# A change to a kernel

A Trainium2 kernel in raw Bass. Each change is traced through the code before it is run; then its result is given, and at the end why.

## The inputs

From the reference program:

~~~python
D_MODEL = 1024
BATCH = 1
SEQ = 256
DEPTH = 2
HEAD_DIM = 64
H_MLA = 8
H_MOBA = 8
MLA_WIDTH = H_MLA * HEAD_DIM
MOBA_WIDTH = H_MOBA * HEAD_DIM
D_MIX = MLA_WIDTH + MOBA_WIDTH
Q_LORA = 256
KV_LORA = 128
NOPE_DIM = 64
ROPE_DIM = 32
V_DIM = HEAD_DIM
QK_DIM = NOPE_DIM + ROPE_DIM
ROPE_THETA = 10000.0
MOBA_BLOCK = 256
MOBA_TOPK = 3
Q_BLOCK = 128
MOBA_Q_CHUNK = 64
N_BUCKETS = 32
REL_MAX_DIST = 4096
EPS = 1e-6
IN_SPLITS = (Q_LORA, KV_LORA, ROPE_DIM, MLA_WIDTH, MOBA_WIDTH, MOBA_WIDTH, MOBA_WIDTH, MOBA_WIDTH)
IN_OFFSETS = (Q_LORA,
              Q_LORA + KV_LORA,
              Q_LORA + KV_LORA + ROPE_DIM,
              Q_LORA + KV_LORA + ROPE_DIM + MLA_WIDTH,
              Q_LORA + KV_LORA + ROPE_DIM + MLA_WIDTH + MOBA_WIDTH,
              Q_LORA + KV_LORA + ROPE_DIM + MLA_WIDTH + 2 * MOBA_WIDTH,
              Q_LORA + KV_LORA + ROPE_DIM + MLA_WIDTH + 3 * MOBA_WIDTH)
GRID_W = 64
BLOCK = 128
NA_HEADS = 8
NA_ROW_K = 8
NA_COL_K = 16
def setup_inputs(seed=0):
    out = dict(first_inputs(seed))
    for name, value in second_inputs(seed + 1).items():
        if name != "x":
            out[name + "_2"] = value
    return out
def setup_inputs(seed=0):
    import zlib
    import numpy as np
    out = dict(_drawn_inputs(seed))
    spreads = {}
    factors = {'norm_g': 4.2,
     'b_ada': 2.977,
     'mla_q_norm_g': 8.0,
     'mla_kv_norm_g': 3.878,
     'mla_q_g': 8.0,
     'mla_k_g': 8.0,
     'moba_q_g': 8.0,
     'moba_k_g': 8.0,
     'sw_sink_2': 21.624,
     'ffn2_post_g_2': 9.765,
     'ffn1_pre_g_2': 6.285,
     'ffn1_post_g_2': 8.0,
     'mix_pre_g_2': 2.815,
     'diff_lambda_k1_2': 7.085,
     'diff_subln_g_2': 4.478,
     'b_gate_2': 5.745,
     'mix_post_g_2': 4.425}
    for name, (base, spread) in spreads.items():
        noise = np.random.default_rng([zlib.crc32(name.encode()), seed]).standard_normal(out[name].shape)
        drawn = base * np.exp(spread * noise) if base else spread * noise
        out[name] = __import__('jax').numpy.asarray(drawn.astype(out[name].dtype))
    for name, factor in factors.items():
        out[name] = (out[name] * factor).astype(out[name].dtype)
    return out
~~~

## The kernel

This version passes the check below. Parts that the changes do not touch are left out, as marked.

~~~python
from collections import deque
from contextlib import ExitStack
import numpy as np
import concourse.bass as bass
from concourse import mybir
F = mybir.dt.float32
R = mybir.dt.float32r
I32 = mybir.dt.int32
ALU = mybir.AluOpType
ACT = mybir.ActivationFunctionType
AX = mybir.AxisListType.X
DM = 1024
NL = 2
EPS = 1e-6
NEG = -1e30
D_FF = 2816
NRAW = 6
NW = 5
AHEAD = 3
STAG = 3
NSTAT = 896
C_ID, C_CAUS, C_SW, C_NA, C_COS, C_SIN, C_INV, C_ZERO, C_ONE, C_OH = (
    0, 128, 384, 768, 832, 960, 1088, 1104, 1360, 1488)
C_END = C_OH + 512
# ... lines 25 to 59 left out
    def up(self, kind, *what):
        self.count[kind] = self.value[(kind, *what)] = self.count.get(kind, 0) + 1
        return self.sem(kind), 1
    def landed(self, kind, *what):
        self.count[kind] = self.value[(kind, *what)] = self.count.get(kind, 0) + 16
        return self.sem(kind), 16
    def at(self, kind, *what):
        return self.sem(kind), self.value[(kind, *what)] if self.known else 1
# ... lines 68 to 70 left out
    def then_inc(self, *a):
        return self
# ... lines 73 to 79 left out
    def wait_ge(self, sem, value):
        if self.seen.get(sem.name, 0) < value:
            self.seen[sem.name] = value
            self.e.wait_ge(sem, value)
# ... lines 84 to 92 left out
        first = self.todo[0]
# ... lines 94 to 99 left out
        old, m = deque(self.todo), self.left
# ... lines 101 to 126 left out
    def get(self):
        self.n += 1
        return self.items[(self.n - 1) % len(self.items)]
class Stream:
    def __init__(self, plan, ahead):
        self.plan, self.ahead, self.taken, self.next, self.freed = plan, ahead, 0, 0, 0
    def lead(self, n):
        self.next += n
        return range(self.next - n, self.next)
# ... lines 136 to 158 left out
    tail = min(tail, len(chunks) - head)
# ... lines 160 to 173 left out
def build(nc, d, out, ctx):
    def sb(name, shape, dt=F, where=ctx):
        return where.enter_context(nc.sbuf_tensor(name, shape, dt))
    sig = Signals(lambda name: ctx.enter_context(nc.semaphore(name)))
    up, at, landed = sig.up, sig.at, sig.landed
    banks = [ctx.enter_context(nc.psum_tensor(f"pb{i}", [128, 512], F))[:, :] for i in range(8)]
    raw = [sb(f"raw{i}", [128, 1024]) for i in range(NRAW)]
    wh = [sb(f"wh{i}", [128, 1024], R) for i in range(NW)]
    wl = [sb(f"wl{i}", [128, 1024], R) for i in range(NW)]
    xt_h, xt_l = sb("xt_h", [128, 8, 256], R), sb("xt_l", [128, 8, 256], R)
    h = sb("h", [128, 2, DM])
    cst = sb("cst", [128, C_OH])
    rows = sb("rows", [128, 128])
    cols = sb("cols", [128, 128])
    bc = sb("bc", [128, 1440])
    st = sb("st", [128, NSTAT])
    scratch = nc.dram_tensor("bias_scratch", (8, 512), F, kind="Internal").ap()
    b1 = ExitStack()
    th1 = [sb(f"th{i}", [128, 512], F, b1) for i in range(2)]
    z0 = sb("z0", [128, 2, 416], F, b1)
    mq = sb("mq", [128, 2, 768], F, b1)
    mkv = sb("mkv", [128, 2, 1024], F, b1)
# ... lines 196 to 203 left out
    mod = sb("mod", [128, 2, 32], F, b1)
    pb1 = [sb(f"pb_{i}", [128, 512], F, b1) for i in range(3)]
    pt1 = [sb(f"pt_{i}", [128, 512], F, b1) for i in range(2)]
    acc = [sb(f"acc{i}", [128, 512], F, b1) for i in range(2)]
    rope = sb("rope", [128, 2, 64], F, b1)
    ang = sb("ang", [128, 8, 32], F, b1)
    posi = sb("posi", [128, 2], I32, b1)
    krg = sb("krg", [128, 2, 64], F, b1)
    dg = sb("dg", [128, 512], F, b1)
    relb = sb("relb", [32, 8], F, b1)
    cg, gp = sb("cg", [128, 8], F, b1), sb("gp", [128, 4], F, b1)
    ac = [sb(f"ac{l}", [128, 8], F, b1) for l in range(NL)]
    gate = mk[:, :, :].rearrange("p a b -> p (a b)")[:, 0:DM]
    xtmp = [dg[:, 0:256], dg[:, 256:512]]
    xn = ob
    gv = sg[:, :, :].rearrange("p t (h u) -> p (t h) u", u=256)
    b1.close()
    b2 = ExitStack()
    ctx.enter_context(b2)
    th2 = [sb(f"ti{i}", [128, 512], F, b2) for i in range(3)]
    ring = [sb(f"ring{i}", [128, DM], F, b2) for i in range(2)]
# ... lines 225 to 242 left out
    pb2 = [sb(f"p2_{i}", [128, 512], F, mx) for i in range(3)]
# ... lines 244 to 248 left out
    XT, XC, BIG, XB = (xt_h, xt_l), (xc_h, xc_l), (big_h, big_l), (xb_h, xb_l)
    row_of, rows_in, n_rows = {}, [], 0
# ... lines 251 to 255 left out
    bc_of, bc_in, n_bc = {}, [], 0
# ... lines 257 to 268 left out
    def stat(n, *name):
        if name not in stat_of:
            stat_of[name] = stat_of.get("next", 0)
            stat_of["next"] = stat_of[name] + n
            assert stat_of["next"] <= NSTAT, stat_of["next"]
        return st[:, stat_of[name]:stat_of[name] + n]
    ident = cst[:, C_ID:C_ID + 128]
    caus = cst[:, C_CAUS:C_CAUS + 256]
    halves = cols[:, 126:127]
# ... lines 278 to 290 stand in the diff
            return {"q": qt[half(hh), hh // 2, t * 128:t * 128 + 128], "k": kt[half(hh), hh // 2, 0:nk], "nk": nk,
                    "bias": mbias[:, hh, 128 - 128 * t:256], "nscale": -0.125, "dv": 64, "o": hh, "si": hh,
                    "v": lambda k: qkv[:, k, 1024 + hh * 64:1024 + hh * 64 + 64]}
        return f
# ... lines 295 to 334 left out
    def pe(e):
# ... lines 336 to 339 left out
        turn_no, pair_no, c_no, w_no = [0], [0], [0], [0]
        def mm(o, a, b, start, stop):
            return e.matmul(o, a, b, start=start, stop=stop)
# ... lines 343 to 345 left out
        def open_bank(i, read_by):
            if i in full:
                w.wait_ge(*at(*full[i]))
            full[i] = read_by
            return banks[i]
        def rot(*read_by):
            turn_no[0] += 1
            return open_bank(4 + (turn_no[0] - 1) % 3, read_by)
# ... lines 354 to 361 left out
        def gemm(g, x, k0, key, src, n0, n, by, head=1, tail=1, between=None, mid=None):
# ... lines 363 to 366 left out
            for gi, group in enumerate(groups(nk, n, head, tail)):
                taken = [take(wv[:, c0:c0 + kk, n0:n0 + n], kk, n, ("mm", g, 1) if c0 + kk == nk else None)
                         for c0, kk in group]
                for t in range(2):
                    o = banks[first_bank + t][:, 0:n]
                    for (c0, kk), (c, hi, lo) in zip(group, taken):
                        for k in range(kk):
                            kx, final = k0 + c0 + k, c0 + k == nk - 1
                            xh, xl = (v[:, kx, t * 128:t * 128 + 128] for v in x)
                            if c0 + k == 0:
                                open_bank(first_bank + t, (by, g, t))
                            w.wait_ge(*at("xh", *key(t, kx)))
# ... lines 379 to 382 left out
                            w.wait_ge(*at("xl", *key(t, kx)))
                            last = mm(o, xl, hi[:, k, :], False, final)
                            if final:
                                last.then_inc(*up("mm", g, t))
                            elif t == 1 and k == kk - 1:
                                last.then_inc(*up("w", c))
                    if gi == 0 and t == 0 and between:
                        between()
                if mid and gi == 1:
                    mid()
                for _ in taken:
                    side.fill()
                    later.fill()
# ... lines 396 to 402 stand in the diff
                            w.wait_ge(*at(*k))
                        last = tr(b[:, j * 256 + t * 128:j * 256 + t * 128 + 128], src(c + j, t))
                last.then_inc(*up("tr", s, c))
        def to_xt_rows(s, src, t, ready, m):
            for c in range(0, 8, m):
                if c < 6:
                    b = rot("xl", s, t, c + m - 1)
                else:
                    b = open_bank(7, ("xl", s, t, c + m - 1))
                for j in range(m):
                    for k in ready(c + j):
                        w.wait_ge(*at(*k))
                    last = tr(b[:, j * 128:j * 128 + 128], src(c + j))
                last.then_inc(*up("tr", s, t, c))
        def turn_heads(s, src, nblk, width, ready):
            for j in range(0, nblk, 2):
                m = min(2, nblk - j)
                b = rot("qk", s, j)
                for i in range(m):
                    for t in range(2):
                        for k in ready(t):
                            w.wait_ge(*at(*k))
                        last = tr(b[0:width, i * 256 + t * 128:i * 256 + t * 128 + 128], src(j + i, t))
                last.then_inc(*up("tr", s, j))
        def attention(name, l, ready, vready):
            line = UNITS[name, l]
            a = (name, l)
            for k in range(NU + 3):
                if 2 <= k <= NU + 1:
# ... lines 432 to 441 left out
                    for j in range(nj):
                        for c in range(nk // 128):
                            last = tr(b[:, j * 256 + c * 128:j * 256 + c * 128 + 128],
                                      p[:, j * 256 + c * 128:j * 256 + c * 128 + 128])
                    last.then_inc(*up("pt", *a, u))
                if k < NU:
# ... lines 448 to 451 left out
                    for j, u in enumerate(line[k][1]):
                        last = mm(b[:, j * 256:j * 256 + u["nk"]], u["q"], u["k"], True, True)
                    last.then_inc(*up("sc", *a, k))
                if k >= 3:
# ... lines 456 to 463 left out
                    for j in range(1 if name == "diff" else 2):
                        u = pr[j]
                        for c in range(u["nk"] // 128):
                            last = mm(banks[7][:, u["o"] * u["dv"]:u["o"] * u["dv"] + u["dv"]],
                                      pt[:, j * 256 + c * 128:j * 256 + c * 128 + 128], u["v"](c), c == 0,
                                      c == u["nk"] // 128 - 1)
                    last.then_inc(*up("pv", *a, i))
                yield
        def ada(tiles):
            for i, (l, j) in enumerate(tiles):
# ... lines 474 to 480 stand in the diff
                        turn_row(*tiles[i - 1])
                        yield
            if tiles:
                turn_row(*tiles[-1])
                yield
        def turn_row(l, j):
            if j >= 4:
                return
# ... lines 489 to 514 stand in the diff
                return ("c", l), kx
            later.add(ada(side_tiles[l, 0]), 5 * len(side_tiles[l, 0]))
            later.over(26)
            gemm(("z", l), XT, 0, xkey, win, 0, 416, "eva")
            if l == 0:
                b = rot("relb8")
                w.wait_ge(*at("rel"))
                w.wait_ge(*at("oh"))
                mm(b[0:8, :], relb[:, :], mq[0:32, 0, 0:512], True, True).then_inc(*up("relmm"))
# ... lines 524 to 661 left out
    def act(e):
        w = Waits(e)
        side, later = Side(), Side()
        stream = Stream(plan, AHEAD + 1)
# ... lines 666 to 668 left out
        def rot():
            turn_no[0] += 1
            return banks[4 + (turn_no[0] - 1) % 3]
        def ac_(o, a, func=ACT.Copy, **kw):
            return e.activation(o, a, func, **kw)
        def take():
            split(stream.take())
        def split(chunks):
            for c in chunks:
                src, kk, n, _, i, ada_ = plan[c]
                if ada_:
                    continue
                w.wait_ge(*at(f"raw{c % NRAW}", c))
                if i >= NW:
                    w.wait_ge(*at(*plan[split_at[i - NW]][3]))
                ac_(wh[i % NW][:, 0:kk * n], raw[c % NRAW][:, 0:kk * n]).then_inc(*up("hi", c))
# ... lines 685 to 694 left out
        def gemm(g, x, nk, n, evac, head=1, tail=1, between=None, mid=None, late=False):
            pair_no[0] += 1
            first_bank = 2 * ((pair_no[0] - 1) % 2)
            left = []
            gs = groups(nk, n, head, tail)
            for gi, group in enumerate(gs):
                for _ in group:
                    take()
                for t in range(2):
                    if any(c0 + kk == nk for c0, kk in group):
                        if late:
                            left.append(t)
                        else:
                            evac(g, t, banks[first_bank + t][:, 0:n])
                    if gi == 0 and t == 0 and between:
                        between()
                    if t == 0 and gi and len(group) > 1:
                        split(stream.early(len(group) - 1))
                stream.freed += len(group)
                if mid and gi == 1:
                    mid()
                for _ in group:
                    side.fill()
                    later.fill()
                for t in left:
                    evac(g, t, banks[first_bank + t][:, 0:n])
            last_read[id(x[0])] = ("mm", g, 1)
# ... lines 722 to 726 left out
        def old_read(x):
            if id(x[0]) in last_read:
                w.wait_ge(*at(*last_read[id(x[0])]))
        def to_xt(s, nch, x, c0, scale=1.0):
            for c in range(0, nch, 2):
                b = rot()
                w.wait_ge(*at("tr", s, c))
                old_read(x)
                ac_(x[0][:, c0 + c:c0 + c + 2, :], b.rearrange("p (c n) -> p c n", n=256),
                    scale=scale).then_inc(*up("xh", s, c + 1))
# ... lines 737 to 748 left out
        def turn_heads(s, nblk, dst, width, old=None, scale=1.0):
# ... lines 750 to 757 left out
        def attention(name, l, sinks=False):
# ... lines 759 to 761 left out
            for k in range(NU + 3):
# ... lines 763 to 773 left out
                if k < NU:
# ... lines 775 to 777 left out
                    for j, u in enumerate(pr):
# ... lines 779 to 781 left out
                        ac_(s, s, ACT.Exp, scale=-1.0, bias=m,
                            accum_out=sums[t][:, u["si"]:u["si"] + 1]).then_inc(*up("exp", *a, k, j))
                        if sinks:
                            w.wait_ge(*at("sink"))
                            ac_(stat(1, "es", k, j), u["sink"], ACT.Exp, scale=-1.0,
                                bias=m).then_inc(*up("es", *a, k, j))
                if name == "diff" and k >= 3 and (k - 3) % 4 == 3:
# ... lines 789 to 791 left out
                    for hh in range(4):
                        ac_(v[:, hh * 128:hh * 128 + 128], O[:, t, hh * 128:hh * 128 + 128], ACT.Square,
                            accum_out=stat(4, "dfss", l, t)[:, hh:hh + 1]).then_inc(*up("dfsq", l, t, hh))
                yield
        def ada(tiles):
            for i in range(len(tiles)):
                for kq in range(4):
                    yield
                    if kq == 0 and i:
                        turn_row(*tiles[i - 1])
                        yield
            if tiles:
                turn_row(*tiles[-1])
                yield
        def turn_row(l, j):
            if j < 4:
                rot()
        def squares(what, src, n, ready):
            v = temp(("ss", *what))
            for k in ready:
# ... lines 812 to 852 stand in the diff
            for t in range(2):
                squares(("zq", l, t), z0[:, t, 0:256], 256, [("eva", ("z", l), t)])
                squares(("zk", l, t), z0[:, t, 256:384], 128, [("eva", ("z", l), t)])
            if l == 0:
                b = rot()
                w.wait_ge(*at("relmm"))
                ac_(mk[0:8, 0, 0:512], b[0:8, :], scale=8.0).then_inc(*up("relb8"))
            gemm(("qb", l), XT, 8, 512, to(lambda t: qkv[:, t, 0:512]))
            for c in range(0, 3, 2):
                m = min(2, 3 - c)
                b = rot()
                w.wait_ge(*at("tr", ("c", l), c))
                old_read(XC)
                for j in range(m):
                    ac_(xc_h[:, c + j, :], b[:, j * 256:j * 256 + 256],
                        scale=col("mla_q_norm_g", 2 * l + c + j) if c + j < 2 else col("mla_kv_norm_g", l)
                        ).then_inc(*up("xh", ("c", l), c + j))
# ... lines 870 to 874 left out
            if l == 0:
                for at_, which, sign in ((0, 0, 1.0), (16, 0, 1.0), (32, 1, -1.0), (48, 1, 1.0)):
                    w.wait_ge(*at("angle", which))
                    ac_(rope[:, :, at_:at_ + 16], ang[:, 5 + which, :].rearrange("p (t f) -> p t f", t=2), ACT.Sin,
                        scale=sign).then_inc(*up("sin", at_))
# ... lines 880 to 890 left out
            def prep():
# ... lines 892 to 896 left out
                for t in range(2):
# ... lines 898 to 901 left out
                    ac_(krg[:, t, 32:64], z0[:, t, 384:416], ACT.Square,
                        accum_out=stat(1, "ssr", l, t)).then_inc(*up("krsq", l, t))
# ... lines 904 to 909 left out
            def silu(g, t, ps):
                v = temp(("evd", g, t))
                w.wait_ge(*at("mm", g, t))
                ac_(v[:, :], ps, ACT.Tanh, scale=0.5).then_inc(*up("tanh", g, t))
# ... lines 914 to 922 left out
            side.drain()
            later.add((None for _ in range(4)), 4)
            later.add(ada(side_tiles[l, 1]), 5 * len(side_tiles[l, 1]))
            later.over(8)
# ... lines 927 to 934 stand in the diff
        rkeep = Ring(rk)
        H = [[("hn", ("b1", 1), t, 512)] for t in range(2)]
        def turn_h(s, g, l, t):
            to_xt_rows(s, t, XT, 2, cscale=lambda c: col(g, 8 * l + c))
        def norm_stats(s):
            for t in range(2):
                for n in range(2):
# ... lines 942 to 944 left out
                    ac_(v[:, :], h[:, t, n * 512:n * 512 + 512], ACT.Square,
                        accum_out=stat(2, "pre", s, t)[:, n:n + 1]).then_inc(*up("nsq", s, t, n))
        def post(g, t, ps):
            s, n0 = g[0], g[-1]
            v = temp(("psq", s, t, n0))
            w.wait_ge(*at("mm", g, t))
# ... lines 951 to 1090 left out
    def dve(e):
        w = Waits(e)
        side, later = Side(), Side()
        stream = Stream(plan, AHEAD)
# ... lines 1095 to 1097 left out
        def rot():
            turn_no[0] += 1
            return banks[4 + (turn_no[0] - 1) % 3]
        def ts(o, a, s1, s2, op0, op1):
            return e.tensor_scalar(o, a, s1, s2, op0) if op1 is None else e.tensor_scalar(o, a, s1, s2, op0, op1)
        def stt(o, a, s, b, op0, op1):
            return e.scalar_tensor_tensor(out=o, in0=a, scalar=s, in1=b, op0=op0, op1=op1)
        def tt(o, a, b, op):
            return e.tensor_tensor(o, a, b, op)
        def ttr(o, a, b, scale, init, op0, op1, acc):
            return e.tensor_tensor_reduce(out=o, in0=a, in1=b, scale=scale, scalar=init, op0=op0, op1=op1,
                                          accum_out=acc)
        def take():
            split(stream.take())
        def split(chunks):
# ... lines 1113 to 1119 stand in the diff
                    w.wait_ge(*at(*plan[split_at[i - NW]][3]))
                w.wait_ge(*at(f"raw{c % NRAW}", c))
# ... lines 1122 to 1128 stand in the diff
                v = chunk_view(raw[c % NRAW], c)[:, k, :]
                weight = stat(8, "c_silu")[:, kx:kx + 1]
                if kx == 0:
                    w.wait_ge(*at(f"raw{c % NRAW}", c))
                    if i >= 2:
                        w.wait_ge(*at("turn", *ada_tiles[i - 2]))
                    ts(acc[i % 2][:, :], v, weight, None, ALU.mult, None).then_inc(*up("acc", l, j, kx))
                else:
                    w.wait_ge(*at(f"raw{c % NRAW}", c))
# ... lines 1138 to 1143 stand in the diff
            temps[1][id(v)] = reader
            return v, before
        def temp(reader):
            v, before = turn_of_temp(reader)
# ... lines 1148 to 1150 left out
        def gemm(g, x, nk, n, evac, head=1, tail=1, between=None, mid=None, late=False):
            pair_no[0] += 1
            first_bank = 2 * ((pair_no[0] - 1) % 2)
            left = []
            for gi, group in enumerate(groups(nk, n, head, tail)):
                for _ in group:
                    take()
                for t in range(2):
                    if any(c0 + kk == nk for c0, kk in group):
                        if late:
                            left.append(t)
                        else:
                            evac(g, t, banks[first_bank + t][:, 0:n])
                    if gi == 0 and t == 0 and between:
                        between()
                    if t == 0 and gi and len(group) > 1:
                        split(stream.early(len(group) - 1))
                stream.freed += len(group)
                if mid and gi == 1:
                    mid()
                for _ in group:
                    side.fill()
                    later.fill()
                for t in left:
                    evac(g, t, banks[first_bank + t][:, 0:n])
            last_read[id(x[0])] = ("mm", g, 1)
        def nothing(g, t, ps):
            pass
        def old_read(x):
            if id(x[0]) in last_read:
                w.wait_ge(*at(*last_read[id(x[0])]))
        def to_xt(s, nch, x, c0, scale=1.0):
            for c in range(0, nch, 2):
                b = rot()
                w.wait_ge(*at("xh", s, c + 1))
                old_read(x)
                stt(x[1][:, c0 + c:c0 + c + 2, :], b.rearrange("p (c n) -> p c n", n=256), scale,
                    x[0][:, c0 + c:c0 + c + 2, :].bitcast(F), ALU.mult, ALU.subtract).then_inc(*up("xl", s, c + 1))
# ... lines 1189 to 1277 left out
        def ada(tiles):
            for i in range(len(tiles)):
                for kq in range(4):
                    yield
                    if kq == 0 and i:
                        turn_row(*tiles[i - 1])
                        yield
            if tiles:
                turn_row(*tiles[-1])
                yield
        def turn_row(l, j):
            if j >= 4:
                return
            b = rot()
            at_ = row_of["b_ada"] + l * 24 + j * 4
            w.wait_ge(*at("turn", l, j))
            w.wait_ge(*at("cols"))
            tt(mod[:, l, j * 4:j * 4 + 4], b[:, 0:4], cols[:, at_:at_ + 4], ALU.add).then_inc(*up("mod", l, j))
        b = rot()
        w.wait_ge(*at("ctr"))
        e.tensor_copy(cols[:, 0:8], b[:, 0:8]).then_inc(*up("ccol"))
        w.wait_ge(*at("ctanh"))
        stt(stat(8, "c_s"), stat(8, "c_t"), 1.0, cols[:, 0:8], ALU.add, ALU.mult).then_inc(*up("cs"))
# ... lines 1301 to 1332 stand in the diff
        p2 = float(np.float32(two_pi - 6.28125))
        p3 = float(np.float32(two_pi - 6.28125 - np.float64(np.float32(two_pi - 6.28125))))
        def reduce_angle(which):
            a0, a1, a2, a3 = (ang[:, i, :] for i in range(4))
            shift = 0.25 if which == 0 else 0.0
            w.wait_ge(*at("ang0", 1))
            ts(a1, a0, 1.0 / two_pi, shift, ALU.mult, ALU.add).then_inc(*up("an", which, 0))
# ... lines 1340 to 1344 left out
            stt(a2, a1, -p1, a0, ALU.mult, ALU.add).then_inc(*up("an", which, 3))
            w.wait_ge(*at("an", which, 3))
            stt(a3, a1, -p2, a2, ALU.mult, ALU.add).then_inc(*up("an", which, 4))
            w.wait_ge(*at("an", which, 4))
            stt(a2, a1, -p3, a3, ALU.mult, ALU.add).then_inc(*up("an", which, 5))
            w.wait_ge(*at("an", which, 5))
            ts(a3, a2, 2.0 * shift * np.pi, float(np.float32(3.1415925)), ALU.add, ALU.min).then_inc(
                *up("an", which, 6))
            w.wait_ge(*at("an", which, 6))
            ts(ang[:, 5 + which, :], a3, float(np.float32(-3.1415925)), None, ALU.max, None).then_inc(
                *up("angle", which))
        def rope1(v, nh, t, key):
            wv, before = turn_of_temp(("rope", *key))
# ... lines 1358 to 1362 left out
            tt(r3[:, :, 16:32], v[:, :, 0:16], same_heads(rope[:, t, 48:64], nh), ALU.mult).then_inc(
                *up("rope_a", *key))
            w.wait_ge(*at("rope_a", *key))
            tt(v, v, same_heads(rope[:, t, 0:32], nh), ALU.mult).then_inc(*up("rope_b", *key))
            w.wait_ge(*at("rope_b", *key))
            tt(v, v, r3, ALU.add).then_inc(*up("rope", *key))
        def moba_norm(nm, off, l):
            for t in range(2):
                sum_squares((nm, l, t), 8, 64, 512)
                var(8, 64, (nm, l, t), ("ss", nm, l, t))
            for t in range(2):
                s3 = heads(qkv[:, t, off:off + 512], 64)
                w.wait_ge(*at("rs", nm, l, t))
                tt(s3, s3, over_heads(stat(8, "rs", nm, l, t), 8, 64), ALU.mult).then_inc(*up("nrm", nm, l, t))
# ... lines 1377 to 1398 stand in the diff
            for t in range(2):
                sum_squares(("zq", l, t), 1, 256, 256)
                sum_squares(("zk", l, t), 1, 128, 128)
                var(1, 256, ("zq", l, t), ("ss", "zq", l, t))
                var(1, 128, ("zk", l, t), ("ss", "zk", l, t))
            for t in range(2):
                for i, (nm, a0, a1) in enumerate((("zq", 0, 256), ("zk", 256, 384))):
                    w.wait_ge(*at("rs", nm, l, t))
                    ts(z0[:, t, a0:a1], z0[:, t, a0:a1], stat(1, "rs", nm, l, t), None, ALU.mult, None).then_inc(
                        *up("zn", l, t, i))
            if l == 0:
# ... lines 1410 to 1412 left out
                w.wait_ge(*at("cst"))
# ... lines 1414 to 1511 left out
            for t in range(2):
                w.wait_ge(*at("od", "mla", l, t))
                w.wait_ge(*at("evd", ("gmoba", l), t))
                stt(ob[:, t, :], ob[:, t, :], 0.5, sg[:, t, :], ALU.mult, ALU.mult).then_inc(*up("sgo", l, t))
            to_xt(("o", l), 8, XT, 0)
            for j2 in range(2):
# ... lines 1518 to 1520 left out
                tt(v, banks[first_bank + j2], v, ALU.add).then_inc(*up("gate", l, j2))
            def out_(g, t, ps):
                n0 = g[2]
                v = temp(("hn", ("b1", l), t, n0))
                w.wait_ge(*at("mm", g, t))
                w.wait_ge(*at("gate", l, 1))
                tt(v[:, :], ps, gate[:, n0:n0 + 512], ALU.mult).then_inc(*up("evd", g, t))
# ... lines 1528 to 1535 stand in the diff
        rkeep, bring = Ring(rk), Ring((0, 1))
        H = [[("hn", ("b1", 1), t, 512)] for t in range(2)]
        def turn_h(s, g, l, t):
            to_xt_rows(s, t, XT, 2, cscale=lambda c: col(g, 8 * l + c))
            if t == 0 and second_rows:
                second_rows.popleft()()
        def norm_stats(s, keep):
            for t in range(2):
# ... lines 1544 to 1547 left out
                tt(stat(1, "pre_s", s, t), ss[:, 0:1], ss[:, 1:2], ALU.add).then_inc(*up("nsum", s, t))
                w.wait_ge(*at("nsum", s, t))
                ts(stat(1, "var", "pre", s, t), stat(1, "pre_s", s, t), 1.0 / DM, EPS, ALU.mult, ALU.add).then_inc(
                    *up("var", "pre", s, t))
            for t in range(2):
                r = stat(1, "rs", "pre", s, t)
                w.wait_ge(*at("rs", "pre", s, t))
                ts(keep[:, t:t + 1], r, 1.0, None, ALU.mult, None)
                ts(keep[:, 2 + t:3 + t], r, 0.5, None, ALU.mult, None)
                stt(keep[:, 4 + t:5 + t], r, 0.5, r, ALU.mult, ALU.mult).then_inc(*up("keep", s, t))
        def bcast():
            return bring.get()
        def post_norm(s, y, i, factor):
            scale = 1.0 / (DM * factor * factor)
# ... lines 1562 to 1775 left out
    def pool(e):
        w = Waits(e)
        bring, ring_read = Ring((0, 1)), {}
        def rstd(n, *name):
            w.wait_ge(*at("var", *name))
            w.wait_ge(*at("half"))
            v = stat(n, "rv", *name[1:]) if name[0] == "rn" else stat(n, "var", *name)
            e.tensor_tensor(stat(n, "rs", *name), v, halves.to_broadcast([128, n]) if n > 1 else halves,
                            ALU.pow).then_inc(*up("rs", *name))
        def bcast(name, l, n0, n, key, read):
            i = bring.get()
            if i in ring_read:
                w.wait_ge(*at(*ring_read[i]))
            ring_read[i] = read
# ... lines 1790 to 1815 stand in the diff
            if l == 0:
                w.wait_ge(*at("relb8"))
                e.dma_start(scratch, mk[0:8, 0, 0:512]).then_inc(*landed("scr"))
                w.wait_ge(*at("scr"))
                e.dma_start(gv, bass.AP(tensor=scratch.tensor, offset=0, ap=[[1, 128], [512, 8], [1, 256]])).then_inc(
                    *landed("gv"))
            for nm in ("qb", "kb"):
# ... lines 1823 to 1828 left out
            w.wait_ge(*at("tr", ("mlak", l), 6))
            e.dma_start(gate, bass.AP(tensor=b_.tensor, offset=b_.offset + 2 * DM, ap=[[0, 128], [1, DM]])).then_inc(
                *landed("bgate", l))
        before = ("b1", 1)
        for l in range(NL):
            for kind in ("f1", "mx", "f2"):
# ... lines 1835 to 1837 left out
                w.wait_ge(*at("hn", before, 1, 512))
# ... lines 1839 to 1868 left out
        return (4 * n + 2 * (n0 // 512) + t) % 3
    def sp(e):
        w = Waits(e)
        for c, (src, kk, n, _, _, _) in enumerate(plan):
# ... lines 1873 to 1879 stand in the diff
            e.dma_start(chunk_view(raw[c % NRAW], c), src).then_inc(*landed(f"raw{c % NRAW}", c))
    for engine in (pe, act, dve, pool, sp):
        engine(Trial())
    sig.restart()
    with nc.Block() as block:
        @block.sync
        def _(e):
            sp(e)
        @block.scalar
        def _(e):
            act(e)
        @block.vector
        def _(e):
            dve(e)
        @block.gpsimd
        def _(e):
            pool(e)
        @block.tensor
        def _(e):
# ... lines 1899 to 1923 left out
~~~

## The check

Each version is built for the chip and then run in the instruction-level simulator with its race detector on. The run must end, and the outputs must be finite and agree with the reference within bounds. A version can fail by a data race, a semaphore race, a deadlock, NaN or inf, wrong values, a read of memory that it has not written, or a refusal by the build. The simulator fills memory that was never written with NaN and refuses most reads of bytes that still belong to an earlier tile.

## Change 1, to the kernel above

~~~diff
--- before.py
+++ after.py
@@ -278,13 +278,15 @@
     ones_col = cst[:, C_ONE:C_ONE + 1]
     ones = cst[:, C_ONE:C_ONE + 128]
     plan, split_at = [], []
-    first_tiles = [(0, j) for j in (0, 2, 1, 3)]
+    first_acc = [mkv[:, 0, :], mkv[:, 1, :]]
     side_tiles = {(0, 0): [(1, 0), (1, 1), (1, 2), (0, 4), (0, 5)], (0, 1): [(1, 3)], (1, 0): [(1, 4), (1, 5)], (1, 1): []}
-    ada_tiles = first_tiles + [x for k in sorted(side_tiles) for x in side_tiles[k]]
+    ada_tiles = [x for k in sorted(side_tiles) for x in side_tiles[k]]
     ada_no = {x: i for i, x in enumerate(ada_tiles)}
     def chunk_view(buf, c):
         kk, n = plan[c][1:3]
         return buf[:, 0:kk * n].rearrange("p (k n) -> p k n", n=n)
+    def first_bank_of(c):
+        return {0: 2, 2: 3, 4: 7}.get(c)
     def moba_unit(l):
         def f(hh, t):
             nk = 128 * (t + 1)
@@ -396,7 +398,10 @@
         def to_xt(s, src, nch, ready, by="xl"):
             for c in range(0, nch, 2):
                 m = min(2, nch - c)
-                b = rot(by, s, c + m - 1)
+                if s == ("x", 0) and first_bank_of(c):
+                    b = open_bank(first_bank_of(c), (by, s, c + m - 1))
+                else:
+                    b = rot(by, s, c + m - 1)
                 for j in range(m):
                     for t in range(2):
                         for k in ready(c + j, t):
@@ -474,7 +479,8 @@
                 wv = d["w_ada"][l].rearrange("(c p) n -> p c n", p=128)
                 for kq in range(4):
                     if len(plan) == c_no[0]:
-                        plan.append((wv[:, 2 * kq:2 * kq + 2, j * 512:j * 512 + 512], 2, 512, None, None, (l, j, kq)))
+                        plan.append((wv[:, 2 * kq:2 * kq + 2, j * 512:j * 512 + 512], 2, 512, None, None,
+                                     ("acc", l, j, 2 * kq + 1)))
                     c_no[0] += 1
                     yield
                     if kq == 0 and i:
@@ -489,26 +495,39 @@
             b = rot("mod", l, j)
             w.wait_ge(*at("acc", l, j, 7))
             w.wait_ge(*at("cst"))
+            if l:
+                a = acc[ada_no[l, j] % 2]
+            else:
+                a = first_acc[j // 2][:, j % 2 * 512:j % 2 * 512 + 512]
             for f in range(4):
-                last = mm(b[:, f:f + 1], acc[ada_no[l, j] % 2][:, f * 128:f * 128 + 128], ones_col, True, True)
+                last = mm(b[:, f:f + 1], a[:, f * 128:f * 128 + 128], ones_col, True, True)
             last.then_inc(*up("turn", l, j))
+        def first_ada(j):
+            wv = d["w_ada"][0].rearrange("(c p) n -> p c n", p=128)
+            for kx in range(8):
+                if len(plan) == c_no[0]:
+                    plan.append((wv[:, kx:kx + 1, j * 512:j * 512 + 1024], 1, 1024, None, None,
+                                 ("first", j, kx) if kx < 7 else ("acc", 0, j + 1, 7)))
+                c_no[0] += 1
         pbuf = {}
         b = rot("ccol")
         w.wait_ge(*at("id"))
         w.wait_ge(*at("c"))
         tr(b[:, 0:8], rows[0:8, :]).then_inc(*up("ctr"))
-        first = ada(first_tiles)
-        for _ in range(5):
-            next(first)
+        first_ada(0)
         b = rot("cols")
         w.wait_ge(*at("rows"))
         tr(b[:, 0:126], rows[0:126, :]).then_inc(*up("rtr"))
-        for _ in range(15):
-            next(first)
+        turn_row(0, 0)
+        turn_row(0, 1)
+        first_ada(2)
         ps, pts = Ring(pb1), Ring(pt1)
         for l in range(NL):
             win = d["w_in"][l]
-            to_xt(("x", l), lambda c, t: xn[:, t, c * 128:c * 128 + 128], 8, lambda c, t: [("xn", l, t)], by="xm")
+            to_xt(("x", l), lambda c, t: xn[:, t, c * 128:c * 128 + 128], 8, lambda c, t: [("xn", l, t)], by="xh")
+            if l == 0:
+                turn_row(0, 2)
+                turn_row(0, 3)
             def xkey(t, kx):
                 return ("x", l), kx
             def ckey(t, kx):
@@ -812,41 +831,60 @@
                 w.wait_ge(*at(*k))
             ac_(v[:, 0:n], src, ACT.Square).then_inc(*up("sq", *what))
         e.dma_start(ident, d["consts"][:, C_ID:C_ID + 128]).then_inc(*landed("id"))
-        for name, r0, n in rows_in:
-            e.dma_start(rows[r0:r0 + n, :], d[name].rearrange("l (c p) -> (l c) p", p=128)).then_inc(
-                *landed("c" if name == "c" else "rows"))
-        e.dma_start(cst[:, 128:], d["consts"][:, 128:C_OH]).then_inc(*landed("cst"))
+        for name, r0, n in rows_in[:1]:
+            e.dma_start(rows[r0:r0 + n, :], d[name].rearrange("l (c p) -> (l c) p", p=128)).then_inc(*landed("c"))
         e.dma_start(h[:, :, :], d["x"].rearrange("b (t p) n -> p (b t) n", p=128)).then_inc(*landed("x"))
         rot()
+        w.wait_ge(*at("id"))
+        ac_(stat(1, "table"), ident[:, 0:1], ACT.Tanh)
         w.wait_ge(*at("ccol"))
         ac_(stat(8, "c_t"), cols[:, 0:8], ACT.Tanh, scale=0.5).then_inc(*up("ctanh"))
+        for name, r0, n in rows_in[1:]:
+            e.dma_start(rows[r0:r0 + n, :], d[name].rearrange("l (c p) -> (l c) p", p=128)).then_inc(*landed("rows"))
+        e.dma_start(cst[:, 128:], d["consts"][:, 128:C_OH]).then_inc(*landed("cst"))
+        e.dma_start(mq[0:32, 0, 0:512], d["consts"][0:32, C_OH:C_END]).then_inc(*landed("oh"))
         stream.lead(16)
-        first = ada(first_tiles)
-        for _ in range(5):
-            next(first)
-        e.dma_start(mq[0:32, 0, 0:512], d["consts"][0:32, C_OH:C_END]).then_inc(*landed("oh"))
         rot()
-        def rows_norm(l, ready):
+        turn_row(0, 0)
+        turn_row(0, 1)
+        def rows_squares(l, m, ready):
             for t in range(2):
                 w.wait_ge(*at(*ready(t)))
                 old_read(XT)
-                ac_(xn[:, t, :], h[:, t, :], ACT.Square,
-                    accum_out=stat(1, "rn", l, t)).then_inc(*up("rsq", l, t))
-        for _ in range(7):
-            next(first)
-        rows_norm(0, lambda t: ("x",))
-        for _ in range(8):
-            next(first)
+                ac_(xn[:, t, m:m + 512], h[:, t, m:m + 512], ACT.Square,
+                    accum_out=stat(1, "rn", l, t, m)).then_inc(*up("rsq", l, t, m))
+        def rows_scale(l, t):
+            w.wait_ge(*at("rs", "rn", l, t))
+            ac_(xn[:, t, :], h[:, t, :], scale=stat(1, "rs", "rn", l, t)).then_inc(*up("xn", l, t))
+        for m in (0, 512):
+            rows_squares(0, m, lambda t: ("x",))
+        rows_scale(0, 0)
+        rows_scale(0, 1)
         ps, pts, pt_read = Ring(pb1), Ring(pt1), {}
         for l in range(NL):
             if l:
-                rows_norm(l, lambda t: ("hn", ("b1", 0), t, 512))
+                rows_squares(l, 512, lambda t: ("hn", ("b1", 0), t, 512))
+                rows_scale(l, 1)
+                x_banks = [rot() for c in range(0, 8, 2)]
+            else:
+                x_banks = [banks[first_bank_of(c)] if first_bank_of(c) else rot() for c in range(0, 8, 2)]
+                turn_row(0, 2)
+                turn_row(0, 3)
+                split(stream.lead(1))
             for c in range(0, 8, 2):
-                rot()
+                b = x_banks[c // 2]
+                w.wait_ge(*at("tr", ("x", l), c))
+                w.wait_ge(*at("ac", l, c // 4))
+                if c or l:
+                    w.wait_ge(*at("xl", ("x", l if c else 0), c - 1 if c else 7))
+                ac_(xtmp[1], b[:, 256:512], ACT.Identity, scale=ac[l][:, c + 1:c + 2],
+                    bias=mod[:, l, c + 1:c + 2]).then_inc(*up("xb", ("x", l), c + 1))
                 for j in range(2):
-                    w.wait_ge(*at("xm", ("x", l), c + j))
+                    w.wait_ge(*at("xb" if j else "xm", ("x", l), c + j))
                     old_read(XT)
-                    ac_(xt_h[:, c + j, :], xtmp[(c + j) % 2]).then_inc(*up("xh", ("x", l), c + j))
+                    ac_(xt_h[:, c + j, :], xtmp[j]).then_inc(*up("xh", ("x", l), c + j))
+                if l == 0 and c < 6:
+                    split(stream.lead(2 if c else 1))
             later.add(ada(side_tiles[l, 0]), 5 * len(side_tiles[l, 0]))
             later.over(26)
             gemm(("z", l), XT, 8, 416, to(lambda t: z0[:, t, :]))
@@ -927,8 +965,11 @@
             to_xt(("o", l), 8, XT, 0)
             def temp_only(g, t, ps):
                 turn_of_temp(("hn", ("b1", l), t, g[2]))
+            def first_half():
+                if l == 0:
+                    rows_squares(1, 0, lambda t: ("hn", ("b1", 0), t, 0))
             for n0 in (0, 512):
-                gemm(("out", l, n0), XT, 8, 512, temp_only, tail=STAG if n0 else 1)
+                gemm(("out", l, n0), XT, 8, 512, temp_only, tail=STAG if n0 else 1, mid=first_half if n0 else None)
             later.drain()
         temps[:] = [Ring(th2), {}]
         ps, pts, pt_read = Ring(pb2), Ring(pt2), {}
@@ -1113,7 +1154,10 @@
             for c in chunks:
                 src, kk, n, _, i, ada_ = plan[c]
                 if ada_:
-                    weigh(c)
+                    if n == 512:
+                        weigh(c)
+                    else:
+                        weigh_row(c)
                     continue
                 w.wait_ge(*at("hi", c))
                 if i >= NW:
@@ -1122,7 +1166,8 @@
                 tt(wl[i % NW][:, 0:kk * n], raw[c % NRAW][:, 0:kk * n], wh[i % NW][:, 0:kk * n].bitcast(F),
                    ALU.subtract).then_inc(*up("lo", c))
         def weigh(c):
-            l, j, kq = plan[c][5]
+            _, l, j, k1 = plan[c][5]
+            kq = k1 // 2
             i = ada_no[l, j]
             for k in range(2):
                 kx = 2 * kq + k
@@ -1138,6 +1183,21 @@
                     w.wait_ge(*at("acc", l, j, kx - 1))
                     stt(acc[i % 2][:, :], v, weight, acc[i % 2][:, :], ALU.mult, ALU.add).then_inc(
                         *up("acc", l, j, kx))
+        def weigh_row(c):
+            v, a = raw[c % NRAW], first_acc[c // 8]
+            kx, j = c % 8, c // 8 * 2
+            weight = stat(8, "c_silu")[:, kx:kx + 1]
+            w.wait_ge(*at(f"raw{c % NRAW}", c))
+            if kx == 0:
+                ts(a, v[:, :], weight, None, ALU.mult, None).then_inc(*up("first", j, 0))
+                return
+            w.wait_ge(*at("first", j, kx - 1))
+            if kx < 7:
+                stt(a, v[:, :], weight, a, ALU.mult, ALU.add).then_inc(*up("first", j, kx))
+                return
+            for i in range(2):
+                o = a[:, i * 512:i * 512 + 512]
+                stt(o, v[:, i * 512:i * 512 + 512], weight, o, ALU.mult, ALU.add).then_inc(*up("acc", 0, j + i, 7))
         def turn_of_temp(reader):
             v = temps[0].get()
             before = temps[1].get(id(v))
@@ -1301,32 +1361,27 @@
         w.wait_ge(*at("cs"))
         ts(stat(8, "c_silu"), stat(8, "c_s"), 0.5, None, ALU.mult, None).then_inc(*up("csil"))
         w.wait_ge(*at("csil"))
-        first = ada(first_tiles)
-        def rows_norm(l):
+        def rows_half(l):
             for t in range(2):
-                w.wait_ge(*at("rsq", l, t))
-                ts(stat(1, "rv", l, t), stat(1, "rn", l, t), 1.0 / DM, EPS, ALU.mult, ALU.add).then_inc(
-                    *up("var", "rn", l, t))
+                w.wait_ge(*at("rsq", l, t, 0))
+                ts(stat(1, "rh", l, t), stat(1, "rn", l, t, 0), 1.0 / DM, EPS, ALU.mult, ALU.add).then_inc(
+                    *up("rh", l, t))
+        def rows_var(l):
             for t in range(2):
-                w.wait_ge(*at("rs", "rn", l, t))
-                ts(xn[:, t, :], h[:, t, :], stat(1, "rs", "rn", l, t), None, ALU.mult, None).then_inc(
-                    *up("xn", l, t))
-        for c in stream.lead(5):
-            weigh(c)
-        for _ in range(5):
-            next(first)
+                w.wait_ge(*at("rsq", l, t, 512))
+                w.wait_ge(*at("rh", l, t))
+                stt(stat(1, "rv", l, t), stat(1, "rn", l, t, 512), 1.0 / DM, stat(1, "rh", l, t), ALU.mult,
+                    ALU.add).then_inc(*up("var", "rn", l, t))
+        split(stream.lead(8))
         b = rot()
         w.wait_ge(*at("rtr"))
         e.tensor_copy(cols[:, 8:126], b[:, 8:126]).then_inc(*up("cols"))
-        for c in stream.lead(5):
-            weigh(c)
-        for _ in range(7):
-            next(first)
-        rows_norm(0)
-        for c in stream.lead(6):
-            weigh(c)
-        for _ in range(8):
-            next(first)
+        split(stream.lead(3))
+        turn_row(0, 0)
+        turn_row(0, 1)
+        rows_half(0)
+        rows_var(0)
+        split(stream.lead(5))
         angi = ang[:, 4, :].bitcast(I32)
         two_pi = 2.0 * np.pi
         p1 = float(np.float32(6.28125))
@@ -1377,22 +1432,44 @@
         ps, p_read = Ring(pb1), {}
         for l in range(NL):
             g8 = cols[:, row_of["norm_g"] + l * 8:row_of["norm_g"] + l * 8 + 8]
-            w.wait_ge(*at("mod", l, 3))
-            stt(ac[l][:, :], mod[:, l, 8:16], 1.0, g8, ALU.add, ALU.mult).then_inc(*up("ac", l))
+            def affine(half):
+                m = slice(4 * half, 4 * half + 4)
+                w.wait_ge(*at("cols"))
+                w.wait_ge(*at("mod", l, 2 + half))
+                stt(ac[l][:, m], mod[:, l, 8 + 4 * half:12 + 4 * half], 1.0, g8[:, m], ALU.add, ALU.mult).then_inc(
+                    *up("ac", l, half))
+            def lower(c):
+                w.wait_ge(*at("xh", ("x", l), c))
+                old_read(XT)
+                tt(xt_l[:, c, :], xtmp[c % 2], xt_h[:, c, :].bitcast(F), ALU.subtract).then_inc(*up("xl", ("x", l), c))
             if l:
-                rows_norm(l)
+                affine(0)
+                affine(1)
+                rows_var(l)
+                w.wait_ge(*at("rs", "rn", l, 0))
+                ts(xn[:, 0, :], h[:, 0, :], stat(1, "rs", "rn", l, 0), None, ALU.mult, None).then_inc(
+                    *up("xn", l, 0))
+                x_banks = [rot() for c in range(0, 8, 2)]
+            else:
+                x_banks = [banks[first_bank_of(c)] if first_bank_of(c) else rot() for c in range(0, 8, 2)]
+                split(stream.lead(1))
+                turn_row(0, 2)
+                affine(0)
             for c in range(0, 8, 2):
-                b = rot()
-                for j in range(2):
-                    v = xtmp[(c + j) % 2]
-                    w.wait_ge(*at("tr", ("x", l), c))
-                    w.wait_ge(*at("ac", l))
-                    ts(v, b[:, j * 256:j * 256 + 256], ac[l][:, c + j:c + j + 1], mod[:, l, c + j:c + j + 1],
-                       ALU.mult, ALU.add).then_inc(*up("xm", ("x", l), c + j))
-                    w.wait_ge(*at("xh", ("x", l), c + j))
-                    old_read(XT)
-                    tt(xt_l[:, c + j, :], v, xt_h[:, c + j, :].bitcast(F), ALU.subtract).then_inc(
-                        *up("xl", ("x", l), c + j))
+                b = x_banks[c // 2]
+                w.wait_ge(*at("tr", ("x", l), c))
+                w.wait_ge(*at("ac", l, c // 4))
+                ts(xtmp[0], b[:, 0:256], ac[l][:, c:c + 1], mod[:, l, c:c + 1], ALU.mult, ALU.add).then_inc(
+                    *up("xm", ("x", l), c))
+                if c == 0 and l == 0:
+                    turn_row(0, 3)
+                    affine(1)
+                if c:
+                    lower(c - 1)
+                if c and l == 0:
+                    split(stream.lead(1 if c == 2 else 2))
+                lower(c)
+            lower(7)
             later.add(ada(side_tiles[l, 0]), 5 * len(side_tiles[l, 0]))
             later.over(26)
             gemm(("z", l), XT, 8, 416, nothing)
@@ -1528,8 +1605,11 @@
                 w.wait_ge(*at("evd", g, t))
                 tt(h[:, t, n0:n0 + 512], h[:, t, n0:n0 + 512], v[:, :], ALU.add).then_inc(
                     *up("hn", ("b1", l), t, n0))
+            def first_half():
+                if l == 0:
+                    rows_half(1)
             for n0 in (0, 512):
-                gemm(("out", l, n0), XT, 8, 512, out_, tail=STAG if n0 else 1)
+                gemm(("out", l, n0), XT, 8, 512, out_, tail=STAG if n0 else 1, mid=first_half if n0 else None)
             later.drain()
         temps[:] = [Ring(th2), {}]
         ps, p_read = Ring(pb2), {}
@@ -1790,26 +1870,29 @@
             a = d[name][l]
             e.dma_start(ring[i][:, 0:n], bass.AP(tensor=a.tensor, offset=a.offset + n0, ap=[[0, 128], [1, n]])
                         ).then_inc(*landed(f"ring{i}", *key))
-        for name, a0, n in bc_in:
-            e.dma_start(bc[:, a0:a0 + n], bass.AP(tensor=d[name].tensor, offset=0, ap=[[0, 128], [1, n]])).then_inc(
-                *landed("bc"))
+        def vectors():
+            for name, a0, n in bc_in:
+                e.dma_start(bc[:, a0:a0 + n], bass.AP(tensor=d[name].tensor, offset=0, ap=[[0, 128], [1, n]])).then_inc(
+                    *landed("bc"))
+            e.memset(cg[:, :], 1.0).then_inc(*up("cgone"))
+            w.wait_ge(*at("cgone"))
+            for l in range(NL):
+                for j, nm in enumerate(("moba_q_g", "moba_k_g", "mla_q_g", "mla_k_g")):
+                    a = d[nm]
+                    for r in range(2 if j < 2 else 1):
+                        e.dma_start(cg[64 * r:64 * r + 64, 4 * l + j:4 * l + j + 1],
+                                    bass.AP(tensor=a.tensor, offset=l * a.shape[1], ap=[[1, 64], [1, 1]])).then_inc(
+                            *landed("cg"))
         e.memset(cols[:, 126:128], -0.5).then_inc(*up("half"))
         e.dma_start(relb[:, :], d["rel_bias"]).then_inc(*landed("rel"))
         for t in range(2):
             e.dma_start(posi[:, t:t + 1], bass.AP(tensor=d["positions"].tensor, offset=128 * t,
                                                   ap=[[1, 128], [1, 1]])).then_inc(*landed("pos"))
-        e.memset(cg[:, :], 1.0).then_inc(*up("cgone"))
-        w.wait_ge(*at("cgone"))
-        for l in range(NL):
-            for j, nm in enumerate(("moba_q_g", "moba_k_g", "mla_q_g", "mla_k_g")):
-                a = d[nm]
-                for r in range(2 if j < 2 else 1):
-                    e.dma_start(cg[64 * r:64 * r + 64, 4 * l + j:4 * l + j + 1],
-                                bass.AP(tensor=a.tensor, offset=l * a.shape[1], ap=[[1, 64], [1, 1]])).then_inc(
-                        *landed("cg"))
         for l in range(NL):
             for t in range(2):
                 rstd(1, "rn", l, t)
+            if l == 0:
+                vectors()
             for t in range(2):
                 rstd(1, "zq", l, t)
                 rstd(1, "zk", l, t)
@@ -1873,7 +1956,7 @@
             if c >= NRAW:
                 old = plan[c - NRAW][5]
                 if old:
-                    w.wait_ge(*at("acc", *old[:2], 2 * old[2] + 1))
+                    w.wait_ge(*at(*old))
                 else:
                     w.wait_ge(*at("hi", c - NRAW))
                     w.wait_ge(*at("lo", c - NRAW))
~~~

### Trace

1. Hunks in order.
 - Setup: `first_tiles` goes. `first_acc` names the two [128,1024] halves of `mkv`. `first_bank_of` maps c=0,2,4 to banks 2,3,7.
 - PE: `to_xt` uses those banks for ("x",0). The plan's sixth field becomes a semaphore key. `first_ada` adds 16 chunks of [128,1,1024]. The turns for (0,2),(0,3) follow the x transposes, and x banks are released by "xh" instead of "xm".
 - ACT: DMA order changes and a table warm-up is added. The row squares are halved, `rows_scale` writes "xn", and ACT writes `xtmp[1]` with "xb". Six chunks are led, and `first_half` runs inside the out gemm.
 - DVE: `weigh_row`, `rows_half`, `rows_var`, `affine`, `lower`, and the same leads and mid.
 - Pool: `vectors()` moves behind the first rstd. SP waits on `at(*old)`.

2. Rotation of banks 4-6. PE takes ccol=1 (bank 4), cols=2 (5), turn(0,0)=3 (6), turn(0,1)=4 (4), x c=6 is 5 (5), turn(0,2)=6 (6), turn(0,3)=7 (4). ACT calls `rot()`, `rot()`, two `turn_row`, one in `x_banks`, two more: 7. DVE takes ccol, cols, two turns, one in `x_banks`, then turn(0,2) and turn(0,3): 7. For l=1 each engine takes four in a row. The numbering agrees.

3. Chunks. c=0..7 go to `first_acc[0]`, 8..15 to `first_acc[1]`. The leads on DVE are 8+3+5=16. kx=0 increments "first",j,0; kx=6 gives "first",j,6; kx=7 waits for it and increments acc(0,j,7), then acc(0,j+1,7). SP at c=6 waits for ("first",0,0). At c=13 it waits for acc(0,1,7), value 2, after both halves of raw1 are read. At c=16 it waits for ("first",2,2). Each raw buffer is read before its refill. Element slices are 0:1024 and 1024:2048, the same columns as tiles 0-1 and 2-3.

4. Does `mkv` clash? It is read by PE in `turn_row` through `first_acc[j // 2]` before gemm ("z",0). Its later use is as layer data; its writing lines are left out. Any evacuation into it waits on a later matmul, and PE matmuls complete in order, so the turns have finished by then. The side tiles get indices 0..7, shifted by four, so `acc` parity is unchanged. Indices 0 and 1 need no wait, since the first tiles no longer touch `acc`. (1,3) at i=5 waits for turn of `ada_tiles[3]`=(0,4), the same tile as before.

5. Startup cycle? DVE: ccol, silu, chunks 0-7, then cols needs rtr. PE sends rtr before `turn_row(0, 0)`, and its rows DMA follows ccol on ACT. `rows_half(0)` needs ACT squares, which need only "x". Then var, pool rs, and ACT "xn". PE transposes into 2, 3, 7, 5 and then turns (0,2),(0,3), whose acc(0,3,7) precedes DVE's wait. `vectors()` comes after the four-step rs for l=0 only, and no printed wait before that needs bc or cg. No cycle.

6. x loop, l=0. c=0: DVE writes `xtmp[0]` (xm 0). ACT writes `xtmp[1]` (xb 1), waits xm 0, writes xh 0, waits xb 1, writes xh 1. DVE does turn(0,3), affine(1), lower(0) after xh 0. c=2: DVE overwrites `xtmp[0]`; ACT's read of it ended with xh 0, waited in lower(0), and DVE's own read is ahead in a strict FIFO. ACT overwrites `xtmp[1]` only after xl 1, which DVE issues in c=2 through `lower(c - 1)`. At c=6, lower(5), lower(6), then lower(7). "xl" counts rise 0..7 in order, as do "xh". For l=1, c=0 ACT waits for xl ("x",0),7 and for a transpose that depends on all of layer 0's h.

7. Operands of ACT's affine: `ac[l][:, c + 1:c + 2]` at c=2 is column 3, half 0; at c=6 it is column 7, half 1. "ac" waits on mod(l,2+half). The count of "mod" is one DVE sequence, so mod(l,0) and mod(l,1) are below it. Bias and scale pointers are legal for an ACTIVATE.

8. Release by xh(c+1): DVE read the bank's first half for xm(c); ACT's xh(c) waited for xm(c), and its own read preceded xb(c+1). Both reads precede the release. Banks 2 and 3 are reopened by the second gemm through `open_bank`. Bank 7's later opening is partly omitted, but PE needs every xl in gemm z first.

9. Can ACT and DVE touch one bank together? Both wait only for tr and ac, then read `b[:, 256:512]` and `b[:, 0:256]`; at l=0, c=0 nothing separates them. The Trainium skill's PSUM page says that two engines on one bank and quadrant collide on the chip, reads against reads included. This is a real hazard on silicon. For memory contents they are two reads of disjoint columns, with no write, so an ordinary data-race test has no conflicting pair. Whether the simulator counts it is not shown; this stays open.

10. Leads in the loop. ACT: 1 + 1 + 2 + 2 = 6 (16..21). DVE: 1 + 1 + 2 + 2 = 6. If chunk 21 had i=5, ACT would wait for PE to finish chunk 16, which needs xl 0 and xl 1; DVE issues those by c=2, before ACT's c=4 lead. Raw 21 replaces chunk 15, already weighed. No deadlock. `Stream.take`'s body is left out, so its behaviour past a lead is not visible.

11. "xn" at l=1: ACT increments for (1,1), DVE for (1,0), on one semaphore. The trial order is act then dve, so (1,1)=3 and (1,0)=4. PE's first wait is for t=0, value 4, with four increments in total, so both must have arrived; the t=1 wait for 3 is then skipped by `seen`. Had the numbers been reversed, 3 could have been met by the wrong one. Here it cannot, and layer 0's wait of 2 precedes both causally.

12. Halved squares at l=1. The mid runs at gi=1 of ("out",0,512). ACT waits for hn(...,0), issued by DVE in the n0=0 gemm, and `old_read` gives mm ("out",0,0), after the transposes of `ob`. The write to `xn[:, t, 0:512]` is safe. DVE's `rows_half(1)` waits for those rsq values. `rows_var` waits for the 512 half and for "rh"; the sum is (a+b)/DM+EPS. DVE's write of `xn[:, 0, :]` follows rs, hence both squares.

13. Stats: new columns are table 1, rn +4, rh 4, in all 9 of `NSTAT` = 896. The former total cannot be formed.

14. Weighing: values, banks, raw reuse and ordering trace clean. The riskiest accesses are the paired ACT/DVE reads of one x bank, which no line orders, and the shared "xn" count, closed by PE waiting for 4 first. The paired reads leave a possible B; otherwise a pass is expected.

Verdict before the run: it passes the check (chance of passing: 66 in 100).

### Result

The version failed with a data race.

~~~text
PsumBankConflict: PSUM bank conflict (core 0): Activation READ(pb2) and the earlier DVE READ(pb2) both use PSUM bank 2, partitions 0-31, and nothing orders them: the earlier instruction is DVE instruction #32 and engine Activation is only synchronized with DVE instructions through #31.
Prior Instruction I-4747 : DVE TensorScalarPtr wait:S[s_ac]>=1 out=[dt.float32@dg_set:[[512, 128], [1, 256]]] in=[dt.float32@pb2_set:[[512, 128], [1, 256]], dt.float32@ac0_set:[[8, 128], [1, 1]], dt.float32@mod_set:[[64, 128], [1, 1]]] op0=AluOpType.mult reverse0=False op1=AluOpType.add reverse1=False apply_transpose=False is_tensor_scalar_addr=False is_scalar_tensor_tensor=False is_tensor_tensor_scan=False negate_second_output=False  update:S[s_xm]++1
Current Instruction I-1619 : ACT Activation wait:S[s_ac]>=1 out=[dt.float32@dg_set+256:[[512, 128], [1, 256]]] in=[dt.float32@pb2_set+256:[[512, 128], [1, 256]], dt.float32@mod_set+1:[[64, 128], [1, 1]], dt.float32@ac0_set+1:[[8, 128], [1, 1]], 0] func=ActivationFunctionType.Identity  update:S[s_xb]++1
~~~

## Trying a fix

Step 9 found this fault: DVE #32, the `ts` into `xtmp[0]` that raises `s_xm`, and ACT's `Identity` that raises `s_xb` read `pb2` unordered, each waiting for `s_ac` >= 1. ACT's read has to wait for "xm" of the same c.

~~~diff
--- before.py
+++ after.py
@@ -876,4 +876,5 @@
                 w.wait_ge(*at("tr", ("x", l), c))
                 w.wait_ge(*at("ac", l, c // 4))
+                w.wait_ge(*at("xm", ("x", l), c))
                 if c or l:
                     w.wait_ge(*at("xl", ("x", l if c else 0), c - 1 if c else 7))
~~~

The added wait puts ACT's read of each x bank after DVE's, in both layers. DVE raises "xm" for c without waiting for anything from ACT's same c, and ACT needed that count before "xh" anyway, so no cycle arises. PE's release by "xh" still covers both reads. What remains is what the stop hid: chunk leads past left-out `Stream.take`, layer 1's shared "xn" count, and other uses of `dg` and `mkv`. These traced clean where printed. Chance of passing: 80 in 100.

The patched version failed with a data race.

~~~text
RaceCondition: Single-core race (core 0)
WRITE(dg) without proper synchronization with prior op READ(dg) which is DVE instruction #35, but this WRITE is only synchronized with DVE instructions through #33.
Prior Instruction I-4753 : DVE TensorTensor wait:S[s_xh]>=1 out=[dt.float32r@xt_l_set:[[2048, 128], [1, 256]]] in=[dt.float32@dg_set:[[512, 128], [1, 256]], dt.float32@xt_h_set:[[2048, 128], [1, 256]]] op=AluOpType.subtract  update:S[s_xl]++1
[cut]
~~~

### A second try, on top of the first

The first fault is gone; one it hid shows. DVE #35 is `lower(0)`, the `tensor_tensor` reading `xtmp[0]`, columns 0 to 255 of `dg`. The message is cut before it names the writer, but only the `ts` into `xtmp[0]` at c=2 fits. DVE's latest wait reaching back to itself is `affine(1)`'s on "mod", which is #33. Before the change, `xm` 2 followed a wait for `xh` 1, which ACT raised after `xm` 1, so `xl` 0 was covered. The change moved columns c+1 to ACT and put `lower(c - 1)` behind the `ts`, which removed that cover. Each `ts` with c above 0 needs "xl" of c-2. ACT's writes of `xtmp[1]` already wait for "xl" c-1. At l=1, c=0, the waits on "rs" and "var" cover the older reads.

~~~diff
--- before.py
+++ after.py
@@ -1461,4 +1461,6 @@
                 w.wait_ge(*at("tr", ("x", l), c))
                 w.wait_ge(*at("ac", l, c // 4))
+                if c:
+                    w.wait_ge(*at("xl", ("x", l), c - 2))
                 ts(xtmp[0], b[:, 0:256], ac[l][:, c:c + 1], mod[:, l, c:c + 1], ALU.mult, ALU.add).then_inc(
                     *up("xm", ("x", l), c))
~~~

The wait targets the increment of `lower(c - 2)`, issued one iteration earlier on DVE, so it always completes and orders the read before the overwrite for c=2, 4 and 6. It adds no increment and no cycle with ACT, whose "xh" c-2 comes first. The remaining risk is a further hidden fault: the omitted layer code that uses `dg` or `mkv`, the leads past `Stream.take`, or layer 1's split "xn". Printed waits cover these as far as visible. Chance of passing: 77 in 100.

The patched version passed the check.

The pass confirms both added waits together, not on a chip. They give the missing order: ACT's read follows DVE's, and `xl` of c-2 precedes each overwrite. Only c=0 of each layer gains order from the `xm` wait; from c=2 on, `xl` c-1 already gave it. The two reads' overlap at c=0 is given up. "These traced clean where printed" is false of `dg`, whose unordered overwrite was printed. No further place to mend shows.

## Why change 1 failed

The deciding rule comes from the first message and from the Trainium skill's PSUM page. Two engines may not access one bank and quadrant at once, even when both read disjoint columns. The old kernel was protected by having DVE alone read these banks.

The second fault has its own rule: program order on DVE does not satisfy this check. A wait, direct or through other engines, or an explicit drain must cover an earlier DVE read before DVE overwrites the bytes. No message shows that a chip would let this overwrite overtake the read, so the second wait is shown to meet the check and no more.

The first fault can also give wrong results on a chip. The page reports ScalarE and VectorE reads overlapping in one bank and quadrant raising `PSUM_COLLISION`, mostly with wrong data.

The trace in hindsight. Step 9 said "nothing separates them", then set the pair aside: "an ordinary data-race test has no conflicting pair. Whether the simulator counts it is not shown". The result shows that the check also counts two unordered accesses to one PSUM bank, and the skill page includes reads against reads. With the missing order established, the verdict should have been a failure.

Step 9's "Both wait only for tr and ac" is false beyond c=0, where ACT waits for `xl` of c-1 as well. DVE issues that after `xm` of c, so c=2, 4 and 6 are ordered, and step 14's "which no line orders" repeats the error. Layer 1's c=0 was open too by the code, since its wait for `xl` 7 of layer 0 orders nothing against layer 1's `xm`.

Step 6 passed the overwrite of `xtmp[0]` at c=2 because "DVE's own read is ahead in a strict FIFO". The second run refuses that order without a wait, so step 14's "ordering trace clean" fails there too.

Step 8 showed only that both reads end before the bank is released, which does not order them with each other. Step 11's count of `xn` holds, and the patched version passes with it unchanged.

To carry over. When a change moves half of a PSUM bank's evacuation to another engine, look on every trip, the first above all, for a wait or a chain of waits that orders the two engines' accesses wherever they share a quadrant. Disjoint columns and the absence of a write do not excuse the pair. Then look at each buffer that the moved work used: the removed instructions may have carried the wait that ordered its reuse on the same engine.
